# A change to a kernel

A Trainium2 kernel in raw Bass. Each change is traced through the code before it is run; then its result is given, and at the end why.

## The inputs

From the reference program:

~~~python
D_MODEL = 1024
BATCH = 1
SEQ = 512
DEPTH = 1
GRID_W = 64
HEAD_DIM = 64
A_HEADS = D_MODEL // (2 * HEAD_DIM)
A_KV_HEADS = A_HEADS // 4
A_WINDOW = 128
A_BLOCK = 128
B_HEADS = D_MODEL // (2 * HEAD_DIM)
B_KH_MAX = 8
B_KW = 16
D_FF = 4 * D_MODEL
EPS = 1e-6
A_WIDTH = A_HEADS * HEAD_DIM
A_KV_WIDTH = A_KV_HEADS * HEAD_DIM
B_WIDTH = B_HEADS * HEAD_DIM
IN_WIDTH = A_WIDTH + 2 * A_KV_WIDTH + 3 * B_WIDTH + 2 * D_MODEL
DEPTH_2 = 2
N_HEADS = D_MODEL // 128
QK_NOPE_DIM = 64
QK_ROPE_DIM = 32
QK_HEAD_DIM = QK_NOPE_DIM + QK_ROPE_DIM
V_HEAD_DIM = 64
ATTN_WIDTH = N_HEADS * V_HEAD_DIM
Q_LORA_RANK = D_MODEL // 4
KV_LORA_RANK = D_MODEL // 4
ROPE_THETA = 10000.0
Q_BLOCK = 128
FOURIER_WIDTH = D_MODEL // 2
FOURIER_GROUP_DIM = 128
N_FOURIER_GROUPS = FOURIER_WIDTH // FOURIER_GROUP_DIM
N_BRANCHES = 2
NORM_EPS = 1e-6
IN_WIDTH_2 = (Q_LORA_RANK + KV_LORA_RANK + QK_ROPE_DIM + ATTN_WIDTH
            + 2 * FOURIER_WIDTH + N_BRANCHES * D_MODEL)
def setup_inputs(seed=0):
    out = dict(first_inputs(seed))
    for name, value in second_inputs(seed + 1).items():
        if name != "x":
            out[name + "_2"] = value
    return out
def setup_inputs(seed=0):
    import zlib
    import numpy as np
    out = dict(_drawn_inputs(seed))
    spreads = {}
    factors = {'norm_mix': 8.0,
     'b_gate': 8.0,
     'sink': 8.0,
     'rpb': 6.852,
     'norm_mlp': 3.139,
     'norm_final': 2.822,
     'norm_g_2': 4.31,
     'q_latent_g_2': 8.0,
     'kv_latent_g_2': 8.0,
     'w_uq_2': 3.374,
     'q_head_g_2': 8.0,
     'k_head_g_2': 8.0,
     'b_merge_2': 8.0}
    for name, (base, spread) in spreads.items():
        noise = np.random.default_rng([zlib.crc32(name.encode()), seed]).standard_normal(out[name].shape)
        drawn = base * np.exp(spread * noise) if base else spread * noise
        out[name] = __import__('jax').numpy.asarray(drawn.astype(out[name].dtype))
    for name, factor in factors.items():
        out[name] = (out[name] * factor).astype(out[name].dtype)
    return out
~~~

## The kernel

This version passes the check below. Parts that the changes do not touch are left out, as marked.

~~~python
from contextlib import ExitStack
import numpy as np
import concourse.bass as bass
from concourse import mybir
F32 = mybir.dt.float32
F32R = mybir.dt.float32r
ALU = mybir.AluOpType
ACT = mybir.ActivationFunctionType
AX_X = mybir.AxisListType.X
P = 128
SEQ = 512
D = 1024
KT = D // P
TT = SEQ // P
HEADS = 8
HD = 64
HALF = HEADS // 2
D_FF = 4 * D
CHUNKS = D_FF // D
LAYERS = 2
QK = 96
NOPE = 64
ROPE = 32
LAT = 256
GRID_W = 64
KH, KW = 8, 16
EPS = 1e-6
MASKED = -1e30
SLAB = 2048
SCOL = 256
GB = 4
# ... lines 32 to 34 left out
TAB_PAD = 64
TAB_H = (2 * KH - 1) * GRID_W
TAB = 8192
BLOCK = KW
HANG = KW // 2
WINDOW = 2 * BLOCK
B_KEYS = (slice(0, 2), slice(1, 3), slice(2, 4), slice(3, None, -3))
B_CHUNKS = ((0, 2), (1, 3), (1, 3), (2, 4))
B_BIAS = (0, 1, 1, 2)
MASKS = ((HANG, WINDOW, 3 * BLOCK, 0), (0, WINDOW, 2 * BLOCK, BLOCK - HANG), (0, WINDOW - HANG, 0, 3 * BLOCK - HANG))
# ... lines 45 to 52 left out
S_A, S_B, S_N2, S_NF, S_L, SL = 2, 34, 66, 68, 69, 36
U_A, U_B, U_L, UL = 0, 32, 64, 32
AHEAD = 3
LP_MERGE, LP_LAT, LP_HEAD = 0, 2 * KT, 2 * KT + 4
LP_N = LP_HEAD + 2 * QK
PASSES = ((0, 0), (0, 1), (1, 0))
FOURIER = (("dim", 0), ("dim", 1), ("seq", 0), ("dim", 2), ("seq", 1), ("dim", 3), ("seq", 2), ("turn", 0), ("seq", 3))
# ... lines 60 to 66 stand in the diff
        self.k += sum(t[0] * t[1] for t in terms if isinstance(t[0], int))
    def __add__(self, n):
        return Num(self.k + n, *self.terms)
    def __sub__(self, n):
        return self + (-n)
    def __mod__(self, m):
        assert all(per % m == 0 for _, per in self.terms)
        return self.k % m
    def __floordiv__(self, m):
        assert all(per % m == 0 for _, per in self.terms)
        return Num(self.k // m, *((r, per // m) for r, per in self.terms))
    def __mul__(self, m):
        return Num(self.k * m, *((r, per * m) for r, per in self.terms))
    def due(self):
        return self.k > 0
    def value(self):
        v = self.k
        for r, per in self.terms:
            v = r * per + v
        return v
# ... lines 87 to 90 left out
        K = Core()
        K.a, K.out = a, out
# ... lines 93 to 109 left out
def allocate(nc, ctx, K):
    def sb(name, shape, dt):
        return ctx.enter_context(nc.sbuf_tensor(name, shape, dt))
    def semaphore(name):
        return ctx.enter_context(nc.semaphore(name))
    K.lp_all = sb("lp_all", [P, LAYERS, LP_N], F32)
    K.r4 = sb("r4", [P, TT], F32)
    K.v4 = sb("v4", [P, TT], F32)
    K.d4 = sb("d4", [P, TT], F32)
    K.lat_v = sb("lat_v", [P, 2 * TT], F32)
    K.lat_d = sb("lat_d", [P, 2 * TT], F32)
    K.lat_r = sb("lat_r", [P, 2 * TT], F32)
    K.nm = sb("nm", [P, 4], F32)
    raw0 = (nc.sbuf_base + 31) // 32 * 32
    assert raw0 % 2048 == 0
    K.raw = sb("raw", [P, 2, SLAB], F32)
    K.w = sb("w", [P, 2, 2, SLAB], F32R)
    K.x = sb("x", [P, KT, SEQ], F32)
    K.gx = sb("gx", [P, 2, KT, SEQ], F32R)
    K.rstd = sb("rstd", [P, SEQ], F32)
    K.sumsq = sb("sumsq", [P, SEQ], F32)
    K.sq = sb("sq", [P, 2, SEQ], F32)
    K.t = sb("t", [P, 3, SEQ], F32)
    p0 = nc.sbuf_base
    sb("pt_area", [P, 8 * 256], F32)
    a0 = nc.sbuf_base
    assert a0 % 2048 == 0
    sb("arena", [P, 84 * 256], F32)
# ... lines 138 to 143 stand in the diff
    K.hr = sb("hr", [P, 2, TT * HEADS], F32)
    K.gains = sb("gains", [P, 4, KT], F32)
    K.norm_all = sb("norm_all", [P, LAYERS + 1, KT], F32)
    K.norm_next = sb("norm_next", [P, KT], F32)
    K.bg = sb("bg", [P, 2 * KT], F32)
    K.sink = sb("sink", [P, HEADS], F32)
    K.den = sb("den", [P, 4], F32)
    K.rden = sb("rden", [P, 4], F32)
    K.prior = sb("prior", [P, TT], F32)
    K.prior2 = sb("prior2", [P, TT], F32)
    K.zeros = sb("zeros", [P, 1], F32)
    K.spare = sb("spare", [P, 1], F32)
    K.unused = sb("unused", [P, 1], F32)
    def at(name, kb, shape, dt, start=None):
        off = (a0 if start is None else start) + kb * 1024
        return nc.alloc_sbuf_tensor_at(name, shape, dt, offset=int(off))
    pt0 = at("pt0", 0, [P, 2, TT, 2, P], F32R, p0)
    K.pt = {"L": [pt0, at("pt1_l", 0, [P, 2, TT, 2, P], F32R, raw0)]}
    K.pt["A"] = K.pt["B"] = [pt0, at("pt1", 0, [P, 2, TT, 2, P], F32R, raw0 + SLAB * 4)]
    K.hsq = at("hsq", 0, [P, 2, HEADS * QK], F32, p0)
    K.sraw = at("sraw", 0, [P, SCOL + SEQ], F32, p0)
    K.zero = at("zero", 6, [P, TAB // P], F32, p0)
    K.rt = at("rt", 6, [P, 2, 2 * P], F32, p0)
    K.qa = at("qa", 0, [P, 2, HALF, SEQ], F32R)
    K.ka = at("ka", 16, [P, 2, SEQ], F32R)
    K.va = at("va", 20, [P, 2, TT, P], F32R)
    K.qb = at("qb", 24, [P, 2, HALF, SEQ], F32R)
    K.kvb = at("kvb", 40, [P, 2 * 2 * HALF * SEQ], F32R)
    n = 2 * HALF * SEQ
    K.kb = K.kvb[:, 0:n].rearrange("p (h t s) -> p h t s", h=2, t=HALF)
# ... lines 174 to 180 stand in the diff
    K.sumsq_f = at("sumsq_f", 0, [P, SEQ], F32)
    K.sq_f = at("sq_f", 2, [P, 2, SEQ], F32)
    K.xin = at("xin", 24, [P, TT, D], F32)
    K.xout = at("xout", 0, [P, TT, D], F32)
    K.v = at("v", 0, [P, 2, TT, SEQ], F32R)
    K.qk = at("qk", 16, [P, 2, TT, HEADS * QK], F32)
    K.ab = at("ab", 40, [P, 2, 2, TT, SCOL], F32R)
    K.rstd_f = at("rstd_f", 40, [P, SEQ], F32)
    K.qkh = K.ab[:, :, :, :, :].rearrange("p r h t s -> p (r h t s)").rearrange(
        "p (r q h s) -> p r q h s", r=2, q=2, h=2)
    K.u = at("u", 56, [P, 2, 4, SEQ], F32R)
    K.kpe = at("kpe", 78, [P, SEQ], F32)
    K.z = at("z", 72, [P, 4, SEQ], F32)
    K.sw = at("sw", 80, [P, 2, SCOL], F32R)
    K.alt = at("alt", 82, [P, SEQ], F32R)
    K.sig2 = at("sig2", 16, [P, 4, SEQ], F32)
    K.m2 = at("m2", 24, [P, 2, KT, SEQ], F32R)
    K.G = [ctx.enter_context(nc.psum_tensor(f"G{i}", [P, 512], F32)) for i in range(GB)]
# ... lines 199 to 204 stand in the diff
    K.par_in = semaphore("par_in")
    K.ones_ok = semaphore("ones_ok")
    K.zero_ok = semaphore("zero_ok")
    K.tab_zeroed = semaphore("tab_zeroed")
    K.tab_in = semaphore("tab_in")
    K.biasb_ok = semaphore("biasb_ok")
    K.w_hi = semaphore("w_hi")
    K.w_lo = semaphore("w_lo")
    K.group_in = semaphore("group_in")
    K.group_hi = semaphore("group_hi")
    K.group_lo = semaphore("group_lo")
    K.fold_ok = semaphore("fold_ok")
    K.va_full = semaphore("va_full")
    K.pt_zero = semaphore("pt_zero")
    K.tile_full = semaphore("tile_full")
    K.tile_out = semaphore("tile_out")
    K.split_hi = semaphore("split_hi")
    K.split_lo = semaphore("split_lo")
    K.s_full = semaphore("s_full")
    K.s_taken = semaphore("s_taken")
    K.sq_ok = semaphore("sq_ok")
    K.sum_ok = semaphore("sum_ok")
    K.gx_hi = semaphore("gx_hi")
    K.gx_lo = semaphore("gx_lo")
    K.stat_sqrt = semaphore("stat_sqrt")
    K.prior_ok = semaphore("prior_ok")
    K.prior_diag = semaphore("prior_diag")
    K.prior_full = semaphore("prior_full")
    K.prior_taken = semaphore("prior_taken")
    K.gain_ok = semaphore("gain_ok")
    K.next_ok = semaphore("next_ok")
    K.stat_rec = semaphore("stat_rec")
    K.stat_diag = semaphore("stat_diag")
    K.x_fin = semaphore("x_fin")
    K.exp_ok = semaphore("exp_ok")
    K.rden_ok = semaphore("rden_ok")
    K.sink_ok = semaphore("sink_ok")
    K.probs_ok = semaphore("probs_ok")
    K.trans_full = semaphore("trans_full")
    K.pt_hi = semaphore("pt_hi")
    K.pt_lo = semaphore("pt_lo")
    K.pv_done = semaphore("pv_done")
    K.qk_hi = semaphore("qk_hi")
    K.sig_ok = semaphore("sig_ok")
    K.mix_ok = semaphore("mix_ok")
    K.up_sq = semaphore("up_sq")
    K.lp_ok = semaphore("lp_ok")
    K.lat_sq = semaphore("lat_sq")
    K.lat_sum = semaphore("lat_sum")
    K.lat_sqrt = semaphore("lat_sqrt")
    K.lat_rec = semaphore("lat_rec")
    K.k_out = semaphore("k_out")
    K.kpe_ok = semaphore("kpe_ok")
    K.kpe_full = semaphore("kpe_full")
    K.head_sq = semaphore("head_sq")
    K.head_red = semaphore("head_red")
    K.head_v = semaphore("head_v")
    K.head_sqrt = semaphore("head_sqrt")
    K.head_rec = semaphore("head_rec")
    K.head_scaled = semaphore("head_scaled")
    K.rope_ok = semaphore("rope_ok")
    K.qk_ready = semaphore("qk_ready")
    K.pool_ok = semaphore("pool_ok")
    K.out_done = semaphore("out_done")
    K.y_hi = semaphore("y_hi")
    K.ab_hi = semaphore("ab_hi")
    K.w_in_sem = [semaphore(f"slab_in{i}") for i in range(2)]
# ... lines 272 to 277 stand in the diff
    tiles += [(3 + t // 2, t % 2, "q", ("qb", t)) for t in range(HALF)]
    tiles += [(5 + t // 2, t % 2, "k", ("kb", t)) for t in range(HALF)]
# ... lines 280 to 282 left out
IN_ENDS = [F_IN + 1] + [F_IN + 1 + max(i for i, t in enumerate(IN_TILES) if t[0] == j) for j in range(1, 9)]
# ... lines 284 to 299 left out
    if to[0] in ("va", "vb"):
# ... lines 301 to 306 left out
def blocks_of(ap):
    return ap.rearrange("p (r b c) -> p b r c", r=KH, c=BLOCK)
def in_places(to, t, g):
    if to[0] == "kb":
        t, g = [v.rearrange("p (r c) -> p r c", r=KH) for v in (t, g)]
        return [(t[:, :, HANG:], g[:, :, :-HANG]), (t[:, :, 0:HANG], g[:, :, -HANG:])]
    if to[0] == "vb":
        rows = g.rearrange("p (r c) -> p r c", r=KH)
        inner = rows[:, :, HANG:-HANG].rearrange("p r (b c) -> p r b c", c=BLOCK)
        ends = g.rearrange("p (r u c) -> p r u c", r=KH, c=HANG)[:, :, ::1 - GRID_W // HANG]
        return [(blocks(t)[:, :, 1:], inner), (t[:, 0:P].rearrange("p (r u c) -> p r u c", r=KH, c=HANG), ends)]
# ... lines 318 to 324 stand in the diff
        self.scaled = Num(3, (layer, 3))
        self.qk0 = Num(0, (layer, 2 * HEADS))
        self.f0 = Num(F_L + 40, (layer, FL)) if kind == "L" else None
        self.K = K
    def where(self, n):
        h, i = divmod(n, TT)
        lo, hi = {"A": (max(0, i - 1), min(TT, i + 2)), "B": B_CHUNKS[i], "L": (0, TT)}[self.kind]
# ... lines 332 to 334 left out
    def g_qk(self, h):
        return self.g0 + (3 * h - 1 if h < 2 else 4 + 3 * (h - 2))
    def f_qk(self, h, q):
        return self.f0 + (2 * h if h else -1) + q + 1
    def split(self, h, q):
        return self.qk0 + 2 * h + q + 1
# ... lines 341 to 347 left out
    def rows(self, ap):
# ... lines 349 to 359 left out
def program_sync(nc, sp, K):
# ... lines 361 to 370 left out
    def columns(w, c0):
        src = w.rearrange("(k p) n -> p k n", p=P)[:, :, c0] if not isinstance(c0, int) else \
# ... lines 373 to 377 left out
    def k_pe(w):
        src = w.rearrange("(k p) n -> p k n", p=P)[:, :, KPE0:KPE0 + P]
# ... lines 380 to 383 left out
    def qa_rows(i):
        src = a["w_in"][0].rearrange("(k p) n -> p k n", p=P)[:, i * HALF:(i + 1) * HALF, QA0:KVA0]
# ... lines 386 to 389 left out
    def pair(wa, wb, c0, permuted):
        def cols(w):
            return w[:, c0] if not isinstance(c0, int) else w[:, c0:c0 + SCOL]
        def pieces(raw):
# ... lines 394 to 397 left out
            rows = cols(wa).rearrange("(e k p) n -> e p k n", e=2, p=HD)
# ... lines 399 to 401 left out
    for i in range(2):
        c = slice(i * D // 2, (i + 1) * D // 2)
        sp.dma_start(K.xin[:, :, c], xs[:, :, c]).then_inc(K.x_in[i], 16)
    def in_slab(j):
        if j < 2:
            slab(Num(j), qa_rows(j))
        else:
            c0 = [KVA0, QB0, QB0 + SCOL, KB0, KB0 + SCOL, VB0, VB0 + SCOL][j - 2]
            slab(Num(j), columns(a["w_in"][0], c0))
    for j in range(3):
        in_slab(j)
# ... lines 413 to 421 stand in the diff
    for l in range(LAYERS + 1):
        sp.dma_start(K.norm_all[:, l, :], by_feature(a["norm_g_2"][min(l, LAYERS - 1)]),
                     allow_slow_non_contiguous=True).then_inc(K.par_in, 16)
    for l in range(LAYERS):
        for c, n, src in ((LP_MERGE, KT, by_feature(a["b_merge_2"][l, 0])),
                          (LP_MERGE + KT, KT, by_feature(a["b_merge_2"][l, 1])),
                          (LP_LAT, 2, by_feature(a["q_latent_g_2"][l])),
                          (LP_LAT + 2, 2, by_feature(a["kv_latent_g_2"][l]))):
# ... lines 430 to 441 stand in the diff
    for h in range(HEADS):
        if h >= 2:
# ... lines 444 to 456 stand in the diff
            slab(Num(J_MERGE + 3 * i), columns(a["w_in"][0], GA0 + i * SCOL))
            slab(Num(J_MERGE + 3 * i + 1), columns(a["w_in"][0], GB0 + i * SCOL))
# ... lines 459 to 461 left out
    sp.wait_ge(K.split_lo, H_MERGE + KT)
    sp.dma_start(K.sraw[:, 0:SCOL], a["dft_dim"]).then_inc(K.group_in, 16)
    sp.dma_start(K.sraw[:, SCOL:SCOL + SEQ], a["dft_alt"]).then_inc(K.group_in, 16)
    with sp.Fori(0, CHUNKS) as c:
# ... lines 466 to 482 left out
        for k, c0 in enumerate((UF0, UF0 + SCOL, ZF0, ZF0 + SCOL)):
# ... lines 484 to 497 left out
    for t in range(TT):
        sp.wait_ge(K.tile_out, g_end + 2 * t + 2)
        sp.dma_start(os_[:, t, :], K.xout[:, t, :]).then_inc(K.out_done, 16)
    sp.wait_ge(K.out_done, 16 * TT)
def program_pool(nc, pool, K):
    nc.gpsimd.memset(K.zero[:, :], 0.0).then_inc(K.zero_ok, 1)
    nc.gpsimd.memset(K.ones[:, :], 1.0).then_inc(K.ones_ok, 1)
    nc.gpsimd.memset(K.mask[:, 0, 0:HANG], MASKED).then_inc(K.mask_ok, 1)
    nc.gpsimd.memset(K.mask[:, 2, WINDOW - HANG:WINDOW], MASKED).then_inc(K.mask_ok, 1)
    def sums(norm):
        for k in range(1, KT):
            pool.wait_ge(K.sq_ok, (norm * KT + k + 1).value())
            if (norm * (KT - 1) + k - 1).due():
                pool.wait_ge(K.sum_ok, (norm * (KT - 1) + k - 1).value())
            nc.gpsimd.tensor_tensor(K.sumsq[:, :], K.sumsq[:, :], K.sq[:, k % 2, :], ALU.add).then_inc(K.sum_ok, 1)
# ... lines 513 to 546 stand in the diff
            v = K.qk[:, q, t, :].rearrange("p (h c) -> p h c", h=HEADS)[:, :, c0:QK]
            nc.gpsimd.tensor_tensor(v, v, g.unsqueeze(1).broadcast_to([P, HEADS, QK - c0]),
                                    ALU.mult).then_inc(K.qk_ready, 1)
    def rotate(l, q, i):
# ... lines 551 to 553 left out
        x1, x2 = x[:, :, :, NOPE:NOPE + half], x[:, :, :, NOPE + half:QK]
        cos = K.rope[:, ts, 0:half].unsqueeze(2).broadcast_to([P, 2, HEADS, half])
# ... lines 556 to 562 left out
        nc.gpsimd.tensor_tensor(ra, x1, cos, ALU.mult).then_inc(K.rope_ok, 1)
        nc.gpsimd.tensor_tensor(rb, x2, sin, ALU.mult).then_inc(K.rope_ok, 1)
        nc.gpsimd.tensor_tensor(rc, x1, sin, ALU.mult).then_inc(K.rope_ok, 1)
        nc.gpsimd.tensor_tensor(x2, x2, cos, ALU.mult).then_inc(K.rope_ok, 1)
        pool.wait_ge(K.rope_ok, (r + 4).value())
        nc.gpsimd.tensor_tensor(x1, ra, rb, ALU.subtract).then_inc(K.rope_ok, 1)
        nc.gpsimd.tensor_tensor(x2, x2, rc, ALU.add).then_inc(K.rope_ok, 1)
    def silu_f(l, t):
        pool.wait_ge(K.sig_ok, (sig_num(l, t) + 1).value())
        nc.gpsimd.tensor_tensor(K.z[:, t, :], K.z[:, t, :], sig_f(K, t), ALU.mult).then_inc(K.pool_ok, 1)
    sums(Num(0))
    pool.wait_ge(K.tab_zeroed, 16)
# ... lines 575 to 583 stand in the diff
    sums(Num(1))
    for k in range(1, KT):
        for i, (total, square) in enumerate(((K.sumsq_f, K.sq_f), (K.sumsq, K.sq))):
# ... lines 587 to 590 left out
            nc.gpsimd.tensor_tensor(total[:, :], total[:, :], square[:, k % 2, :], ALU.add).then_inc(K.sum_ok, 1)
    for l in range(LAYERS):
        for i, (one, two) in enumerate(((K.sq[:, 0, :], K.sq[:, 1, :]), (K.hsq[:, 0, 0:SEQ], K.hsq[:, 1, 0:SEQ]))):
            pool.wait_ge(K.lat_sq, Num(2 * i + 2, (l, 4)).value())
            nc.gpsimd.tensor_tensor(one, one, two, ALU.add).then_inc(K.lat_sum, 1)
        pool.wait_ge(K.prior_taken, Num(1, (l, 1)).value())
        pool.wait_ge(K.tile_out, Num(G_L + 5, (l, GL)).value())
        for k in range(KT):
            nc.gpsimd.tensor_tensor(K.x[:, k, :], K.x[:, k, :], K.gains[:, 2, k:k + 1].broadcast_to([P, SEQ]),
                                    ALU.mult).then_inc(K.x_fin, 1)
        for k in range(KT):
            pool.wait_ge(K.x_fin, Num(k + 1, (l, 2 * KT)).value())
            nc.gpsimd.tensor_tensor(K.x[:, k, :], K.x[:, k, :], K.rstd_f[:, :], ALU.mult).then_inc(K.x_fin, 1)
# ... lines 604 to 610 left out
        for t in range(HALF):
            pool.wait_ge(K.sig_ok, (sig_num(l, 4 + t) + 1).value())
            nc.gpsimd.tensor_tensor(K.sq[:, t % 2, :], K.sq[:, t % 2, :], K.t[:, t % 3, :],
                                    ALU.mult).then_inc(K.pool_ok, 1)
            pool.wait_ge(K.pool_ok, Num(4 + 2 * t + 1, (l, 12)).value())
            nc.gpsimd.tensor_tensor(K.t[:, t % 3, :], K.sq[:, t % 2, :], K.z[:, t, :],
                                    ALU.mult).then_inc(K.pool_ok, 1)
# ... lines 618 to 624 left out
def program_act(nc, act, K):
    a = K.a
    act.dma_start(K.ident[:, :], a["ident"]).then_inc(K.ident_in, 16)
    act.dma_start(K.gains[:, 0, :], by_feature(a["norm_mix"][0]), allow_slow_non_contiguous=True).then_inc(K.gain_in, 16)
    def split(j, used, n=SLAB):
        act.wait_ge(K.w_in_sem[j % 2], ((j // 2 + 1) * 64).value())
        if used.due():
            act.wait_ge(K.tile_full, used.value())
        nc.scalar.activation(K.w[:, j % 2, 0, 0:n], K.raw[:, j % 2, 0:n], ACT.Copy).then_inc(K.w_hi, 1)
# ... lines 634 to 640 left out
    def norm_tile(norm, k, gains, ready):
        act.wait_ge(K.tile_out, ready.value())
# ... lines 643 to 646 left out
        nc.scalar.activation(K.gx[:, 0, k, :], K.x[:, k, :], ACT.Copy,
                             scale=gains[:, k:k + 1]).then_inc(K.gx_hi, 1)
    def final_tile(k, ready):
        act.wait_ge(K.tile_out, ready.value())
# ... lines 651 to 655 left out
        nc.scalar.activation(K.sq[:, k % 2, :] if k else K.sumsq[:, :], K.x[:, k, :], ACT.Square,
                             scale=gain).then_inc(K.sq_ok, 1)
        nc.scalar.activation(K.gx[:, 0, k, :], K.x[:, k, :], ACT.Copy,
                             scale=K.gains[:, 3, k:k + 1]).then_inc(K.gx_hi, 1)
    def stat(norm, s):
        act.wait_ge(K.s_taken, (s + 1).value())
        nc.scalar.activation(K.d4[:, :], K.v4[:, :], ACT.Sqrt).then_inc(K.stat_sqrt, 1)
    def hi(dst, src):
        nc.scalar.activation(dst, src, ACT.Copy).then_inc(K.split_hi, 1)
# ... lines 665 to 672 stand in the diff
            _, _, _, lo, hi_ = A.where(n)
            width = A.first() + (hi_ - lo) * P
            act.wait_ge(K.s_taken, (S + n + 1).value())
            if (U + n - 2).due():
                act.wait_ge(K.trans_full, (U + n - 2).value())
            nc.scalar.activation(K.t[:, n % 3, 0:width], K.sq[:, n % 2, 0:width], ACT.Exp, bias=K.nm[:, n % 4:n % 4 + 1],
                                 scale=-1.0, accum_out=K.den[:, n % 4:n % 4 + 1]).then_inc(K.exp_ok, 1)
        def out_hi(h):
            act.wait_ge(K.pv_done, A.pairs(2 * h + 1).value())
# ... lines 682 to 684 left out
            nc.scalar.activation(A.rows(q[r, 0, t, :]), A.in_order(K.G[A.g_out(h) % GB][r, :]), ACT.Copy).then_inc(K.y_hi, 1)
# ... lines 686 to 689 left out
        for n in range(HEADS * TT):
# ... lines 691 to 699 left out
            if A.pairs(m - 2).due():
                act.wait_ge(K.pv_done, A.pairs(m - 2).value())
            nc.scalar.activation(K.pt[A.kind][m % 2][:, 0, lo:hi_, e, :],
                                 K.T[(U + n) % 2][:, 0:(hi_ - lo) * P].rearrange("p (k c) -> p k c", c=P),
                                 ACT.Copy).then_inc(K.pt_hi, 1)
# ... lines 705 to 708 left out
    def sigmoid(dst, src, bias=0.0):
        nc.scalar.activation(dst, src, ACT.Sigmoid, bias=bias).then_inc(K.sig_ok, 1)
    def merge(sig, dst, bias, j, g, f, mix, pair_, first=None):
        for b in range(2):
# ... lines 713 to 715 left out
            for k in range(2):
                col = b * KT + 2 * pair_ + k
# ... lines 718 to 732 left out
    for k, (j, _, form, to) in enumerate(IN_TILES):
# ... lines 734 to 756 left out
    def chunk(c, last=False):
# ... lines 758 to 776 left out
    for l in range(LAYERS):
# ... lines 778 to 783 left out
        for k in range(4):
            if k == 0:
                split(j + 2, f + 2, KT * P)
            act.wait_ge(K.tile_out, (g + k + 1).value())
            nc.scalar.activation(squares[k], K.t[:, k % 3, :], ACT.Square).then_inc(K.lat_sq, 1)
            nc.scalar.activation(K.u[:, 0, k, :], K.t[:, k % 3, :], ACT.Copy,
                                 scale=K.lp[:, LP_LAT + k:LP_LAT + k + 1]).then_inc(K.split_hi, 1)
# ... lines 791 to 795 left out
        for t in range(TT):
            for half in range(2):
                k = 2 * t + half
                act.wait_ge(K.tile_out, (g + 12 + k + 1).value())
                hi(K.v[:, 0, t, half * SCOL:(half + 1) * SCOL], K.t[:, k % 3, 0:SCOL])
        for i in range(4):
            if i != 2:
                split(j + 6 + i, f + 20 + 2 * i)
            for k in range(2 * i, 2 * i + 2):
                for n in HEAD_SQUARES[k]:
                    q, t = divmod(n, TT)
                    act.wait_ge(K.tile_out, (g + (4, 12)[q] + 2 * t + 2).value())
# ... lines 808 to 810 left out
                if k == HEAD_ROOT:
                    act.wait_ge(K.head_v, Num(1, (l, 1)).value())
# ... lines 813 to 819 stand in the diff
                else:
                    act.wait_ge(K.tile_out, (g + 20 + k + 1).value())
# ... lines 822 to 824 left out
        for stage, grp in FOURIER:
# ... lines 826 to 829 left out
            if stage == "dim":
                for half in range(2):
                    act.wait_ge(K.tile_full, (f + gi + 1).value())
                    c = ab_columns(half)
                    nc.scalar.activation(K.ab[:, grp % 2, 0, 2 * half:2 * half + 2, c],
                                         K.G[(g + gi) % GB][:, :].rearrange("p (t c) -> p t c", t=2)[:, :, c],
                                         ACT.Copy).then_inc(K.ab_hi, 1)
# ... lines 837 to 840 left out
            else:
                act.wait_ge(K.tile_out, (g + gi + 1).value())
# ... lines 843 to 848 left out
        for i in range(2):
            split(j + 11 + i, f + 56 + 2 * i)
            for t in range(2 * i, 2 * i + 2):
                act.wait_ge(K.pool_ok, Num(4 + 2 * t - 2, (l, 12)).value())
                act.wait_ge(K.tile_out, (g + 64 + t + 1).value())
# ... lines 854 to 866 left out
def program_vector(nc, dve, K):
    def split(j, n=SLAB):
        dve.wait_ge(K.w_hi, (j + 1).value())
        s = j % 2
        nc.vector.tensor_tensor(K.w[:, s, 1, 0:n], K.raw[:, s, 0:n], K.w[:, s, 0, 0:n].bitcast(F32),
                                ALU.subtract).then_inc(K.w_lo, 1)
# ... lines 873 to 881 left out
    def lo_gain(dst, src, gain, hi, done):
        nc.vector.scalar_tensor_tensor(out=dst, in0=src, scalar=gain, in1=hi.bitcast(F32), op0=ALU.mult,
                                       op1=ALU.subtract).then_inc(done, 1)
# ... lines 885 to 889 left out
    def psum(g):
        return K.G[g % GB]
    def normed(dst, g, f, scale=1.0, to=("",)):
        full(f)
        places = zip(in_places(to, dst, psum(g)[:, :]), in_places(to, dst, K.rstd[:, :]))
        for (dst, src), (_, rstd) in places:
# ... lines 896 to 909 left out
    def stat(norm, s):
        dve.wait_ge(K.s_full, (s + 1).value())
        nc.vector.tensor_scalar(K.v4[:, :], K.S[s % 2][:, 0:TT], 1.0 / D, EPS, ALU.mult, ALU.add).then_inc(K.s_taken, 1)
        dve.wait_ge(K.stat_sqrt, (norm + 1).value())
        rsqrt(K.r4[:, :], K.d4[:, :], K.v4[:, :], K.stat_rec, norm * 4)
    def diagonal(tile, r, done):
        nc.vector.tensor_tensor(tile.rearrange("p (t c) -> p t c", t=TT), K.ident[:, :].unsqueeze(1).broadcast_to([P, TT, P]),
                                r.unsqueeze(2).broadcast_to([P, TT, P]), ALU.mult).then_inc(done, 1)
# ... lines 918 to 924 left out
    def layer_stat(l, s, meanwhile):
# ... lines 926 to 929 left out
        nc.vector.tensor_tensor(K.prior2[:, :], K.prior[:, :], K.prior[:, :], ALU.mult).then_inc(K.prior_ok, 1)
        dve.wait_ge(K.s_full, (s + 1).value())
        dve.wait_ge(K.prior_ok, Num(2, (l, 4)).value())
        nc.vector.scalar_tensor_tensor(out=K.v4[:, :], in0=K.S[s % 2][:, 0:TT], scalar=1.0 / D, in1=K.prior2[:, :],
                                       op0=ALU.mult, op1=ALU.mult).then_inc(K.s_taken, 1)
        dve.wait_ge(K.s_taken, (s + 1).value())
        nc.vector.tensor_scalar(K.v4[:, :], K.v4[:, :], EPS, None, ALU.add).then_inc(K.prior_ok, 1)
# ... lines 937 to 939 left out
        nc.vector.tensor_tensor(K.r4[:, :], K.r4[:, :], K.prior[:, :], ALU.mult).then_inc(K.prior_ok, 1)
# ... lines 941 to 943 left out
        dve.wait_ge(K.prior_full, Num(1, (l, 1)).value())
        nc.vector.tensor_copy(K.rstd_f[:, :], K.T[1][:, :]).then_inc(K.prior_taken, 1)
# ... lines 946 to 953 stand in the diff
        def scores(n):
            h = n // TT
            t, e, i, b0, b1 = A.where(n)
            c = slice(A.first(), A.first() + (b1 - b0) * P)
            first, scale = 3.0e38, -1.0
# ... lines 959 to 966 left out
            if A.kind == "A":
# ... lines 968 to 970 left out
                head = e * HALF + t
                first = K.sink[:, head:head + 1]
# ... lines 973 to 979 stand in the diff
                scale = K.hr[:, 0, i * HEADS + h:i * HEADS + h + 1]
            if A.kind != "L":
                dve.wait_ge(K.s_full, (S + n + 1).value())
            nc.vector.tensor_tensor_reduce(K.sq[:, n % 2, c], K.S[(S + n) % 2][:, 0:(b1 - b0) * P], bias, scale, first,
                                           ALU.add, ALU.min, K.nm[:, n % 4:n % 4 + 1]).then_inc(K.s_taken, 1)
# ... lines 985 to 988 left out
        def out(h):
# ... lines 990 to 992 left out
            if A.kind == "L":
                dve.wait_ge(K.pv_done, A.pairs(2 * h + 1).value())
                nc.vector.tensor_copy(K.z[r, t, :], psum(g)[r, :]).then_inc(K.tile_out, 1)
# ... lines 996 to 998 left out
            nc.vector.tensor_tensor(A.rows(q[r, 1, t, :]), A.in_order(psum(g)[r, :]), A.rows(q[r, 0, t, :]).bitcast(F32),
                                    ALU.subtract).then_inc(K.tile_out, 1)
        def low(n):
# ... lines 1002 to 1004 left out
            nc.vector.tensor_tensor(K.pt[A.kind][m % 2][:, 1, b0:b1, e, :],
                                    K.T[(U + n) % 2][:, 0:(b1 - b0) * P].rearrange("p (k c) -> p k c", c=P),
                                    K.pt[A.kind][m % 2][:, 0, b0:b1, e, :].bitcast(F32), ALU.subtract).then_inc(K.pt_lo, 1)
# ... lines 1008 to 1029 left out
    def merge(sig, dst, j, g, f, h, mix, sig0, pair_, first=None):
# ... lines 1031 to 1040 left out
        for k in range(2):
            for b in range(2):
# ... lines 1043 to 1046 left out
                nc.vector.tensor_tensor(s, psum(g + n)[:, :], s, ALU.mult).then_inc(K.tile_out, 1)
# ... lines 1048 to 1050 left out
    for k in range(KT + 1):
        if k < KT:
            full(Num(F_X + k))
            nc.vector.tensor_copy(K.x[:, k, :], psum(Num(G_X + k))[:, :]).then_inc(K.tile_out, 1)
# ... lines 1055 to 1061 left out
    def in_lo(k):
        _, _, form, to = IN_TILES[k]
        src = K.T[turns(k) % 2][:, :] if form == "turn" else K.t[:, k % 3, :]
        lo(in_dest(K, to, 1), in_shape(to, src), in_dest(K, to, 0), Num(H_IN + k))
    last = -1
    for k, (j, _, form, to) in enumerate(IN_TILES):
# ... lines 1068 to 1078 left out
        if k:
            in_lo(k - 1)
    in_lo(len(IN_TILES) - 1)
# ... lines 1082 to 1089 stand in the diff
    for i in range(4):
        merge(K.sig1, K.big, Num(J_MERGE + 3 * i), Num(G_MERGE + 8 * i), Num(F_MERGE + 8 * i),
              Num(H_MERGE + 2 * i), Num(2 * i), Num(4 * i), i)
    def residual(k, g, f):
        full(f)
        nc.vector.tensor_tensor(K.x[:, k, :], psum(g)[:, :], K.x[:, k, :], ALU.add).then_inc(K.tile_out, 1)
    for i in range(4):
        split(Num(J_OUT + i + 1))
# ... lines 1098 to 1104 left out
    nc.vector.tensor_tensor(K.gains[:, 3, :], K.gains[:, 2, :], K.norm_all[:, 0, :], ALU.mult).then_inc(K.gain_ok, 1)
    def chunk(c, last=False):
        def up_lo(k):
            lo(K.big[:, 1, k, :], K.sq[:, k % 2, :], K.big[:, 0, k, :], Num(H_MLP + k, (c, 8)))
        for i in range(8):
            for k in range(2 * i, 2 * i + 2):
                g, f = Num(G_MLP + k, (c, 16)), Num(F_MLP + k, (c, 16))
                if i < 4:
                    full(f)
                    nc.vector.scalar_tensor_tensor(out=K.t[:, k % 3, :], in0=psum(g)[:, :], scalar=0.0, in1=K.rstd[:, :],
                                                   op0=ALU.max, op1=ALU.mult).then_inc(K.tile_out, 1)
# ... lines 1116 to 1135 left out
    for l in range(LAYERS):
# ... lines 1137 to 1181 left out
        for t in range(TT):
            for half in range(2):
# ... lines 1184 to 1186 left out
                src = psum(g + k)[:, :].rearrange("p (h c) -> p h c", h=n)
# ... lines 1188 to 1198 left out
        def fold(k):
# ... lines 1200 to 1206 left out
            nc.vector.tensor_tensor(folded[:, half + 1:SEQ], u[:, 1:half], u[:, :half:-1],
                                    ALU.subtract).then_inc(K.fold_ok, 1)
        def u_lo(k):
            lo(K.u[:, 1, k, :], K.sq[:, k % 2, :], K.u[:, 0, k, :], h + 12 + k)
        def head_roots():
            dve.wait_ge(K.head_sqrt, Num(1, (l, 1)).value())
            rsqrt(K.hr[:, :, :], K.hd_[:, :, :], K.hs[:, :, :], K.head_rec, Num(0, (l, 4)))
            nc.vector.tensor_scalar(K.hr[:, 0, :], K.hr[:, 0, :], -float(QK) ** -0.5, None, ALU.mult).then_inc(K.head_scaled, 1)
        def key_scale(i):
# ... lines 1216 to 1218 left out
            nc.vector.tensor_tensor(v, v, r.unsqueeze(2).broadcast_to([P, 2 * HEADS, QK]),
                                    ALU.mult).then_inc(K.head_scaled, 1)
        for i in range(4):
            if i != 2:
                split(j + 6 + i)
            for k in range(2 * i, 2 * i + 2):
                for n in HEAD_SQUARES[k]:
                    dve.wait_ge(K.head_sq, Num(n + 1, (l, 2 * TT)).value())
                    nc.vector.tensor_reduce(K.hs[:, n // TT, (n % TT) * HEADS:(n % TT + 1) * HEADS],
                                            K.hsq[:, n % 2, :].rearrange("p (h c) -> p h c", h=HEADS), AX_X,
                                            ALU.add).then_inc(K.head_red, 1)
                if k == HEAD_ROOT - 1:
                    dve.wait_ge(K.head_red, Num(2 * TT, (l, 2 * TT)).value())
                    nc.vector.tensor_scalar(K.hs[:, :, :], K.hs[:, :, :], 1.0 / QK, EPS, ALU.mult, ALU.add).then_inc(K.head_v, 1)
                if i < 2:
# ... lines 1234 to 1237 left out
                    normed(K.t[:, k % 3, :], g + 20 + k, f + 20 + k)
                    if k:
                        fold(k - 1)
# ... lines 1241 to 1249 stand in the diff
                if k == HEAD_ROOT:
                    head_roots()
# ... lines 1252 to 1256 left out
        for stage, grp in FOURIER:
            if (stage, grp) == ("seq", 0):
                split(j + 10)
            if stage == "dim":
                for half in range(2):
# ... lines 1262 to 1265 left out
                    nc.vector.tensor_tensor(part[:, 1], psum(g + gi)[:, :].rearrange("p (t c) -> p t c", t=2)[:, :, c],
                                            part[:, 0].bitcast(F32), ALU.subtract).then_inc(K.tile_out, 1)
# ... lines 1268 to 1271 left out
            else:
# ... lines 1273 to 1276 left out
                nc.vector.tensor_tensor(K.t[:, (grp + 2) % 3, :], psum(g + gi)[:, :], K.z[:, grp, :],
                                        ALU.mult).then_inc(K.tile_out, 1)
# ... lines 1279 to 1311 left out
def program_pe(nc, pe, K):
# ... lines 1313 to 1345 left out
    def stat_sum(norm, s, sums=K.sumsq):
        pe.wait_ge(K.sum_ok, (norm * (KT - 1) + KT - 1).value())
        if (s - 1).due():
            pe.wait_ge(K.s_taken, (s - 1).value())
        for t in range(TT):
            mm = nc.tensor.matmul(K.S[s % 2][:, t:t + 1], sums[:, t * P:(t + 1) * P], K.ones[:, 0:1],
                                  start=True, stop=True)
        mm.then_inc(K.s_full, 1)
# ... lines 1354 to 1466 left out
    def in_turn(k):
        pe.wait_ge(K.tile_out, G_IN + k + 1)
# ... lines 1469 to 1474 left out
    for k, (j, m, form, to) in enumerate(IN_TILES):
# ... lines 1476 to 1484 left out
    pe.wait_ge(K.pt_zero, 2)
    attention(Heads(K, "A"))
    attention(Heads(K, "B"))
    def heads_ready():
        pe.wait_ge(K.tile_out, G_B + HEADS)
# ... lines 1490 to 1495 left out
    def chunk(c, **first):
        eight(Num(J_MLP, (c, 8)), Num(G_MLP, (c, 16)), gx, **first)
        eight(Num(J_MLP + 4, (c, 8)), Num(G_MLP + 8, (c, 16)), big, split_ready(Num(H_MLP, (c, 8))))
# ... lines 1499 to 1506 stand in the diff
        for k in range(4):
            slab_ready(j + k // 2)
# ... lines 1509 to 1515 stand in the diff
                stat_spread(norm - 1, s)
        slab_ready(j + 2)
# ... lines 1518 to 1522 left out
        for i, sums in enumerate((K.sq[:, 0, :], K.hsq[:, 0, 0:SEQ])):
# ... lines 1524 to 1600 left out
def constants():
# ... lines 1602 to 1606 left out
    col = np.arange(GRID_W)
    start = np.clip(col - KW // 2, 0, GRID_W - KW)
    near = ((col[None, :] >= start[:, None]) & (col[None, :] < start[:, None] + KW))[::-1]
    c["mask"] = np.tile(np.where(near, f(0), f(MASKED)), (2, 1)).astype(f)
# ... lines 1611 to 1634 left out
~~~

## The check

Each version is built for the chip and then run in the instruction-level simulator with its race detector on. The run must end, and the outputs must be finite and agree with the reference within bounds. A version can fail by a data race, a semaphore race, a deadlock, NaN or inf, wrong values, a read of memory that it has not written, or a refusal by the build. The simulator fills memory that was never written with NaN and refuses most reads of bytes that still belong to an earlier tile.

## Change 1, to the kernel above

~~~diff
--- before.py
+++ after.py
@@ -60,7 +60,7 @@
 HEAD_SQUARES = ((0, 1), (2, 3), (4, 5), (6, 7), (), (), (), ())
 HEAD_ROOT = 4
 KEY_SCALE = {5: 0, 6: 1}
-PAR_DMAS = 6 + 3 * KH + LAYERS * 7
+PAR_DMAS = 6 + LAYERS * 9
 class Num:
     def __init__(self, k, *terms):
         self.k, self.terms = k, tuple(t for t in terms if not isinstance(t[0], int))
@@ -138,6 +138,7 @@
     K.ident = sb("ident", [P, P], F32)
     K.ones = sb("ones", [P, P], F32)
     K.rope = sb("rope", [P, TT, ROPE], F32)
+    K.head_gain = sb("head_gain", [P, 2, 4], F32)
     K.lp = sb("lp", [P, LP_N], F32)
     K.hs = sb("hs", [P, 2, TT * HEADS], F32)
     K.hd_ = sb("hd_", [P, 2, TT * HEADS], F32)
@@ -174,7 +175,7 @@
     K.vb = K.kvb[:, n:2 * n].rearrange("p (h t s) -> p h t s", h=2, t=TT)
     K.big = K.kvb[:, :].rearrange("p (h t s) -> p h t s", h=2, t=KT)
     K.mask = at("mask", 72, [P, 3, WINDOW], F32)
-    K.rawb = at("rawb", 72.5, [P, KH, WINDOW], F32)
+    K.rawb = [at(f"rawb{i}", kb, [P, KH, WINDOW], F32) for i, kb in enumerate((72.5, 83))]
     K.biasa = at("biasa", 74, [P, 2, 3 * P], F32)
     K.biasb = at("biasb", 77, [P, 2, 3, KH * WINDOW], F32)
     K.sig1 = at("sig1", 74, [P, 4, SEQ], F32)
@@ -199,6 +200,7 @@
     K.S = [ctx.enter_context(nc.psum_tensor(f"S{i}", [P, 512], F32)) for i in range(2)]
     K.T = [ctx.enter_context(nc.psum_tensor(f"T{i}", [P, 512], F32)) for i in range(2)]
     K.tab = nc.dram_tensor("bias_table", (TAB,), F32).ap()
+    K.rows = nc.dram_tensor("bias_rows", (BLOCK * HEADS * (2 * KH - 1) * WINDOW,), F32).ap()
     K.x_in = [semaphore(f"x_in{i}") for i in range(2)]
     K.ident_in = semaphore("ident_in")
     K.gain_in = semaphore("gain_in")
@@ -272,6 +274,8 @@
     K.biasa_in = [semaphore(f"biasa_in{i}") for i in range(2)]
     K.biasb_in = semaphore("biasb_in")
     K.mask_ok = semaphore("mask_ok")
+    K.mask_in = semaphore("mask_in")
+    K.rows_in = semaphore("rows_in")
 def in_tiles():
     tiles = [(1, t, "q", ("qa", t)) for t in range(HALF)]
     tiles += [(2, 1, "turn", ("va", 0)), (2, 0, "k", ("ka", 0))]
@@ -318,7 +322,7 @@
     return [(t, g)]
 class Heads:
     def __init__(self, K, kind, layer=0):
-        self.kind = kind
+        self.kind, self.layer = kind, layer
         self.u0 = {"A": Num(U_A), "B": Num(U_B), "L": Num(U_L, (layer, UL))}[kind]
         self.s0 = {"A": Num(S_A), "B": Num(S_B), "L": Num(S_L + 4, (layer, SL))}[kind]
         self.g0 = {"A": Num(G_A), "B": Num(G_B), "L": Num(G_L + 40, (layer, GL))}[kind]
@@ -413,9 +417,8 @@
     for i, gain in ((1, a["norm_mlp"][0]), (2, a["norm_final"])):
         sp.dma_start(K.gains[:, i, :], by_feature(gain), allow_slow_non_contiguous=True).then_inc(K.par_in, 16)
     for v, (x0, x1, row, col) in enumerate(MASKS):
-        for r in range(KH):
-            sp.dma_start(K.mask[r * BLOCK:(r + 1) * BLOCK, v, x0:x1],
-                         a["mask"][row:row + BLOCK, col:col + x1 - x0]).then_inc(K.par_in, 16)
+        near = bass.AP(a["mask"].tensor, row * GRID_W + col, [[0, KH], [GRID_W, BLOCK], [1, x1 - x0]])
+        sp.dma_start(K.mask[:, v, x0:x1], near).then_inc(K.mask_in, 16)
     sp.dma_start(K.bg[:, :], by_feature(a["b_gate"][0]), allow_slow_non_contiguous=True).then_inc(K.par_in, 16)
     sp.dma_start(K.sink[:, :], a["sink"][0].partition_broadcast(P)).then_inc(K.par_in, 16)
     sp.dma_start(K.rope[:, :, :], a["rope"].rearrange("(t p) c -> p t c", p=P)).then_inc(K.par_in, 16)
@@ -430,12 +433,27 @@
             sp.dma_start(K.lp_all[:, l, c:c + n], src, allow_slow_non_contiguous=True).then_inc(K.par_in, 16)
         for c, g in ((LP_HEAD, a["q_head_g_2"]), (LP_HEAD + QK, a["k_head_g_2"])):
             sp.dma_start(K.lp_all[:, l, c:c + QK], g[l].partition_broadcast(P)).then_inc(K.par_in, 16)
+        for q, g in enumerate((a["q_head_g_2"], a["k_head_g_2"])):
+            sp.dma_start(K.head_gain[0:NOPE, q, l:l + 1], g[l][0:NOPE].rearrange("(k p) -> p k", p=NOPE),
+                         allow_slow_non_contiguous=True).then_inc(K.par_in, 16)
     sp.wait_ge(K.zero_ok, 1)
     sp.dma_start(K.tab.rearrange("(p n) -> p n", p=P), K.zero[:, :]).then_inc(K.tab_zeroed, 16)
     sp.wait_ge(K.tab_zeroed, 16)
     rows = K.tab[TAB_PAD:TAB_PAD + HEADS * TAB_H].rearrange("(r c) -> r c", c=GRID_W)
     sp.dma_start(rows[:, 0:2 * KW - 1], a["rpb"][0].rearrange("h r c -> (h r) c")).then_inc(K.tab_in, 16)
-    for j in range(3, 9):
+    in_slab(3)
+    sp.wait_ge(K.tab_in, 16)
+    shifted = bass.AP(K.tab.tensor, TAB_PAD - HANG, [[1, BLOCK], [GRID_W, HEADS * (2 * KH - 1)], [1, WINDOW]])
+    sp.dma_start(K.rows.rearrange("(c r x) -> c r x", c=BLOCK, x=WINDOW), shifted).then_inc(K.rows_in, 16)
+    def bias_rows(h):
+        per = (2 * KH - 1) * WINDOW
+        src = bass.AP(K.rows.tensor, h * per, [[WINDOW, KH], [HEADS * per, BLOCK], [1, KH * WINDOW]])
+        sp.dma_start(K.rawb[h % 2][:, :, :], src).then_inc(K.biasb_in, 16)
+    in_slab(4)
+    sp.wait_ge(K.rows_in, 16)
+    for h in range(2):
+        bias_rows(h)
+    for j in range(5, 9):
         in_slab(j)
     slab(Num(J_MERGE), columns(a["w_in"][0], GA0))
     slab(Num(J_MERGE + 1), columns(a["w_in"][0], GB0))
@@ -444,13 +462,9 @@
             sp.wait_ge(K.s_taken, S_A + TT * (h - 1))
         head = (h % 2) * HALF + h // 2
         sp.dma_start(K.biasa[:, h % 2, :], a["alibi"][head]).then_inc(K.biasa_in[h % 2], 16)
-    sp.wait_ge(K.tab_in, 16)
-    for h in range(HEADS):
-        if h:
-            sp.wait_ge(K.biasb_ok, 3 * h)
-        for r in range(KH):
-            src = bass.AP(K.tab.tensor, TAB_PAD + h * TAB_H + r * GRID_W - HANG, [[1, BLOCK], [GRID_W, KH], [1, WINDOW]])
-            sp.dma_start(K.rawb[r * BLOCK:(r + 1) * BLOCK, :, :], src).then_inc(K.biasb_in, 16)
+    for h in range(2, HEADS):
+        sp.wait_ge(K.biasb_ok, 3 * (h - 1))
+        bias_rows(h)
     sp.wait_ge(K.pv_done, HEADS * TT)
     for i in range(4):
         if i:
@@ -513,34 +527,36 @@
     def probabilities(A):
         for n in range(HEADS * TT):
             _, _, _, lo, hi = A.where(n)
-            if A.kind == "B" and n % TT == 0 and n // TT + 1 < HEADS:
-                masked(n // TT + 1)
             c = slice(A.first(), A.first() + (hi - lo) * P)
             pool.wait_ge(K.rden_ok, (A.u0 + n + 1).value())
             p = K.t[:, n % 3, c]
             nc.gpsimd.tensor_tensor(p, p, K.rden[:, n % 4:n % 4 + 1].broadcast_to([P, (hi - lo) * P]),
                                     ALU.mult).then_inc(K.probs_ok, 1)
-            if A.kind == "B" and n == 1:
-                for i, (chunk, e) in enumerate(((0, 1), (3, 0))):
-                    pool.wait_ge(K.pv_done, HEADS * TT // 2 - 1 + i)
-                    nc.gpsimd.memset(K.pt["B"][i][:, :, chunk, e, :].bitcast(F32), 0.0).then_inc(K.pt_zero, 1)
-    def masked(h):
-        pool.wait_ge(K.biasb_in, 16 * KH * (h + 1))
-        pool.wait_ge(K.mask_ok, 2)
+            if A.kind == "B":
+                if n == 1:
+                    clear_b(0)
+                if n == 3:
+                    clear_b(1)
+                if n // TT + 1 >= 2 and n // TT + 1 < HEADS and n % TT < 3:
+                    masked(n // TT + 1, n % TT)
+    def clear_b(i):
+        pool.wait_ge(K.pv_done, HEADS * TT // 2 - 1 + i)
+        nc.gpsimd.memset(K.pt["B"][i][:, :, 3 * i, 1 - i, :].bitcast(F32), 0.0).then_inc(K.pt_zero, 1)
+    def masked(h, v):
+        pool.wait_ge(K.biasb_in, 16 * (h + 1))
         if h >= 2:
             pool.wait_ge(K.s_taken, S_B + TT * (h - 1))
-        raw = K.rawb[:, :, :].rearrange("p r (o c) -> p o r c", c=BLOCK)
-        for v in range(3):
-            near = K.mask[:, v, :].rearrange("p (o c) -> p o c", c=BLOCK).unsqueeze(2).broadcast_to([P, 2, KH, BLOCK])
-            nc.gpsimd.tensor_tensor(K.biasb[:, h % 2, v, :].rearrange("p (o r c) -> p o r c", r=KH, c=BLOCK), raw, near,
-                                    ALU.add).then_inc(K.biasb_ok, 1)
+        raw = K.rawb[h % 2][:, :, :].rearrange("p r (o c) -> p o r c", c=BLOCK)
+        near = K.mask[:, v, :].rearrange("p (o c) -> p o c", c=BLOCK).unsqueeze(2).broadcast_to([P, 2, KH, BLOCK])
+        nc.gpsimd.tensor_tensor(K.biasb[:, h % 2, v, :].rearrange("p (o r c) -> p o r c", r=KH, c=BLOCK), raw, near,
+                                ALU.add).then_inc(K.biasb_ok, 1)
     def mixed(sig, h0, g0):
         for m in range(2):
             pool.wait_ge(K.tile_out, (g0 + 4 + 2 * m + 2).value())
             pool.wait_ge(K.split_lo, (h0 + m - 1).value())
             nc.gpsimd.tensor_tensor(K.t[:, m, :], sig[:, m, :], sig[:, 2 + m, :], ALU.add).then_inc(K.mix_ok, 1)
     def gain(l, q):
-        c0 = q * NOPE
+        c0 = NOPE
         g = K.lp[:, LP_HEAD + q * QK + c0:LP_HEAD + (q + 1) * QK]
         for t in range(TT):
             pool.wait_ge(K.head_sq, Num(TT * q + t + 1, (l, 2 * TT)).value())
@@ -575,9 +591,12 @@
     nc.gpsimd.memset(K.pt["A"][0][:, :, 2, 0, :].bitcast(F32), 0.0).then_inc(K.pt_zero, 1)
     pool.wait_ge(K.w_lo, J_MERGE + 1)
     nc.gpsimd.memset(K.pt["A"][1][:, :, 1, 1, :].bitcast(F32), 0.0).then_inc(K.pt_zero, 1)
+    pool.wait_ge(K.mask_ok, 2)
+    pool.wait_ge(K.mask_in, 16 * len(MASKS))
+    for h in range(2):
+        for v in range(3):
+            masked(h, v)
     probabilities(Heads(K, "A"))
-    pool.wait_ge(K.par_in, 16 * PAR_DMAS)
-    masked(0)
     probabilities(Heads(K, "B"))
     for i in range(4):
         mixed(K.sig1, Num(H_MERGE + 2 * i), Num(G_MERGE + 8 * i))
@@ -665,8 +684,8 @@
     def qk_hi(A, h):
         for q in range(2):
             act.wait_ge(K.tile_full, A.f_qk(h, q).value())
-            nc.scalar.activation(K.qkh[0:QK, h % 2, q, 0, :], K.G[(A.g_qk(h) + q) % GB][0:QK, :],
-                                 ACT.Copy).then_inc(K.qk_hi, 1)
+            nc.scalar.activation(K.qkh[0:QK, h % 2, q, 0, :], K.G[(A.g_qk(h) + q) % GB][0:QK, :], ACT.Copy,
+                                 scale=1.0 if q else K.head_gain[0:QK, 0, A.layer:A.layer + 1]).then_inc(K.qk_hi, 1)
     def attention(A):
         U, S = A.u0, A.s0
         def exps(n):
@@ -813,7 +832,7 @@
                     nc.scalar.activation(K.hd_[:, :, :], K.hs[:, :, :], ACT.Sqrt).then_inc(K.head_sqrt, 1)
                 if i < 2:
                     for m in {0: (), TT - 1: (TT - 2, TT - 1)}.get(k, (k - 1,)):
-                        if m == TT - 1:
+                        if k == TT - 1 and m == TT - 2:
                             split(j + 8, f + 24)
                         act.wait_ge(K.fold_ok, Num(m + 1, (l, TT)).value())
                         hi(K.u[:, 0, m, :], K.sq[:, m % 2, :])
@@ -946,8 +965,8 @@
     def qk_lo(A, h):
         for q in range(2):
             dve.wait_ge(K.qk_hi, A.split(h, q).value())
-            nc.vector.tensor_tensor(K.qkh[0:QK, h % 2, q, 1, :], psum(A.g_qk(h) + q)[0:QK, :],
-                                    K.qkh[0:QK, h % 2, q, 0, :].bitcast(F32), ALU.subtract).then_inc(K.tile_out, 1)
+            lo_gain(K.qkh[0:QK, h % 2, q, 1, :], psum(A.g_qk(h) + q)[0:QK, :],
+                    1.0 if q else K.head_gain[0:QK, 0, A.layer:A.layer + 1], K.qkh[0:QK, h % 2, q, 0, :], K.tile_out)
     def attention(A, first=None):
         U, S = A.u0, A.s0
         total = HEADS * TT
@@ -973,7 +992,7 @@
                 if i < 2:
                     nc.vector.tensor_copy(K.sq[:, n % 2, 0:1], first)
             elif A.kind == "B":
-                dve.wait_ge(K.biasb_ok, 3 * (h + 1))
+                dve.wait_ge(K.biasb_ok, 3 * h + B_BIAS[i] + 1)
                 bias = K.biasb[:, h % 2, B_BIAS[i], :]
             else:
                 bias = K.zeros[:, :].broadcast_to([P, SEQ])
@@ -1082,8 +1101,10 @@
     dve.wait_ge(K.par_in, 16 * PAR_DMAS)
     nc.vector.tensor_scalar(K.sink[:, :], K.sink[:, :], -1.0, None, ALU.mult).then_inc(K.sink_ok, 1)
     nc.vector.memset(K.zeros[:, :], 0.0).then_inc(K.sink_ok, 1)
-    both = [K.lp_all[:, :, LP_HEAD + q * QK:LP_HEAD + q * QK + NOPE] for q in range(2)]
-    nc.vector.tensor_tensor(both[0], both[0], both[1], ALU.mult).then_inc(K.sink_ok, 1)
+    nc.vector.memset(K.head_gain[NOPE:QK, 0, :], 1.0)
+    nc.vector.tensor_tensor(K.head_gain[0:NOPE, 0, 0:LAYERS], K.head_gain[0:NOPE, 0, 0:LAYERS],
+                            K.head_gain[0:NOPE, 1, 0:LAYERS],
+                            ALU.mult).then_inc(K.sink_ok, 1)
     dve.wait_ge(K.sink_ok, 3)
     attention(Heads(K, "A"))
     attention(Heads(K, "B"))
@@ -1241,9 +1262,9 @@
                     if k > 1:
                         u_lo(k - 2)
                     if k == TT - 1:
+                        split(j + 8)
                         fold(k)
                         u_lo(k - 1)
-                        split(j + 8)
                         u_lo(k)
                 else:
                     normed(K.z[:, k - 4, :], g + 20 + k, f + 20 + k)
@@ -1499,8 +1520,6 @@
     chunk(0, ready=norm_ready(Num(KT)), norm=(Num(1), Num(S_N2)))
     with pe.Fori(1, CHUNKS) as c:
         chunk(c)
-    stat_sum(Num(3), Num(S_NF), K.sumsq_f)
-    pe.wait_ge(K.group_lo, 1)
     for l in range(LAYERS):
         j, g, f, h, s = (Num(n, (l, per)) for n, per in ((J_L, JL), (G_L, GL), (F_L, FL), (H_L, HL), (S_L, SL)))
         norm = Num(3, (l, 1))
@@ -1509,7 +1528,11 @@
             fm(g + k, wcol(j + k // 2, k % 2), gx,
                ready=norm_ready(Num(2 * KT, (l, KT))) if k == 0 else None)
             if k == 0:
+                if l == 0:
+                    stat_sum(Num(3), Num(S_NF), K.sumsq_f)
+                    pe.wait_ge(K.group_lo, 1)
                 stat_sum(norm, s)
+            if k == (1 if l == 0 else 0):
                 pe.wait_ge(K.prior_diag, Num(1, (l, 1)).value())
                 nc.tensor.matmul(K.T[1][:, :], K.ones[:, :], K.sq[:, 1, :], start=True, stop=True).then_inc(K.prior_full, 1)
             if k == 1:
~~~

### Trace

1. Hunks in order.
 - `PAR_DMAS` becomes `6 + LAYERS * 9`.
 - New `K.head_gain` [P,2,4].
 - `K.rawb` becomes two buffers at 72.5 and 83 KB.
 - New DRAM `K.rows`; new semaphores `mask_in`, `rows_in`.
 - `Heads` keeps `layer`.
 - The 24 mask DMAs become 3 on `mask_in`.
 - SP gains 4 `head_gain` DMAs, a `K.tab`→`K.rows` copy, `bias_rows(0)` and `(1)` early, and the rest later.
 - Pool: `masked(h, v)` is split by v, heads 0 and 1 are masked before attention A, `clear_b` is split out, and `gain` covers only the rope columns.
 - ACT `qk_hi` and DVE `qk_lo` apply `head_gain`; the `split(j + 8)` positions move.
 - DVE waits `biasb_ok` per variant.
 - PE moves `stat_sum(Num(3), ...)` and the `group_lo` wait after the first `fm` of layer 0; the prior matmul goes to k == 1 there.

2. `par_in` count: gains 2, bg, sink and rope 3, norm_all 3, and per layer 4 + 2 + 2 = 8, so 16. The total is 24, and 6 + 18 = 24. This closes.

3. Masks: v=0 reads rows 48..63, columns 0..23, into columns 8..31, and the two memsets fill the hanging columns. `[[0, KH], [GRID_W, BLOCK], [1, x1 - x0]]` repeats 16 rows 8 times, matching partition r*16+c. Pool waits `mask_in` at 48, the full sum of three DMAs, so no partial count matters.

4. Arena: mask 72 to 72.375, rawb0 72.5 to 73.5, biasa 74 to 77, biasb 77 to 83, rawb1 83 to 84; the arena is 84 KB. `alt` at 82..84 overlaps rawb1, but its source `sraw` is loaded only after `split_lo` reaches `H_MERGE + KT`, past attention B. Closed on the printed lines.

5. Bias addressing: `shifted` starts at 64-8=56; its last element is 56+15+119*64+31=7718, below 8192. `K.rows` holds 16*120*32=61440 elements. `bias_rows(h)` reads h*480 + r*32 + c*3840 + y, and with y = k*32+x that is row h*15+r+k of shift c. The old source was `TAB_PAD + h * TAB_H + r * GRID_W - HANG` plus c + k*64 + x, the same element. `tab_in` and `rows_in` are each waited at 16 before the dependent copy. The DMAs pair [128,8,32] with [8,16,256]: counts agree, and whether the builder takes unequal dims is not settled by a printed line.

6. Is `biasb_in` sound? SP runs
 `for h in range(2):` / `bias_rows(h)`
 with no wait between, and each ends `.then_inc(K.biasb_in, 16)`. Pool runs `masked(0, 0)` with `pool.wait_ge(K.biasb_in, 16 * (h + 1))`, which is 16. Both DMAs can be in flight, writing `rawb[0]` and `rawb[1]`, on one semaphore. The Trainium skill's DMA page says that a DMA's 16 is made of separate per-engine increments, that completion is not FIFO per issuing engine, and that two in-flight DMAs sharing one semaphore can let an intermediate wait pass early. So 16 can be met by increments of DMA 1 while part of DMA 0 is outstanding.

7. Does some other wait order DMA 0 before Pool's read? Pool has passed `w_lo` at `J_MERGE + 1`, `mask_ok` 2 and `mask_in` 48. The slab of `J_MERGE` is issued after the bias DMAs on SP. SP waits on `biasb_in` nowhere in the printed lines. In the old text the next head's DMAs followed `biasb_ok` at 3*h, and the wait was for the entire `16 * KH * (h + 1)` batch, so heads never overlapped. The suspicion stands. It repeats at h=4: SP issues after `biasb_ok` 9, which proves only that `masked(2)` finished, while DMA 3 may be outstanding and Pool waits 64 for it. Two-deep streams elsewhere, `w_in_sem`, `biasa_in` and `x_in`, use one semaphore per slot.

8. Buffer reuse: bias DMA h into `rawb[h % 2]` waits `biasb_ok` 3*(h-1), so `masked(h-2)` has read it. `masked(h, ...)` waits `s_taken` at S_B+4(h-1), so head h-2's reads of `biasb[h % 2]` are over. Both close.

9. Deadlock over `biasb_ok`? Pool n=4 emits `masked(2,0)` after waiting `rden_ok` of tile 4. DVE `scores(8)` needs 7. With `AHEAD = 3`, scores(8) would belong with tile 5, after rden(4); scores(11) needs 9, given at pool n=6, before rden(8). The driving loop is left out, so this rests on AHEAD alone. `clear_b(1)` at n=3 waits `pv_done` 16, the last A pair, which needs no B work; no cycle appears.

10. `head_gain`: rows 0..63 are loaded under `par_in`, waited by DVE. The memset of rows 64..95 has no increment of its own, but the next DVE instruction increments `sink_ok`, and the two touch different partitions. VectorE is strict FIFO by the skill; later DVE increments on the way to `qk_hi` cover it. Columns 2 and 3 stay unread by `A.layer`. `lo_gain` has one PSUM input and an SBUF [96,1] scalar, which is legal. The nope gains product moves from `lp_all` to the transposed rows 0..63, and `gain` with `c0 = NOPE` handles rope; the arithmetic is unchanged.

11. Moved split: ACT at k=3 now emits `split(j + 8)` before `hi` of u 2. DVE at k=3 runs fold(2), u_lo(1), `split(j + 8)`, fold(3), u_lo(2), u_lo(3). u_lo(1) needs ACT's m=1 from the k=2 trip, and fold(2) precedes the split, so the engines agree in order.

12. PE: the final `stat_sum` follows one `fm`, with `norm_ready` and `slab_ready` waits in front of it. The S order 68 then 69 is kept. Whether DVE takes slab j's split before waiting on `s_full` lies in left-out lines.

13. Weighing: the printed fault is step 6, a 16-count wait that increments of two unordered DMAs can meet; it is present from Pool's first `masked(0, 0)`, before attention A. Stale bias data would be a consequence of it. The unequal DMA shapes and the hidden DVE order are lesser, unsettled risks. The forecast is that the detector reports a semaphore race on `biasb_in`.

Verdict before the run: it fails with a semaphore race (chance of passing: 22 in 100).

### Result

The version failed with a semaphore race.

~~~text
SemaphoreRace: Pool (I-641) waits for semaphore $174 biasb_in >= 16, which can be met by SP (I-139) (incremented it to 16) and also by SP (I-140) (incremented it to 32): on hardware the wait may pass after either.
~~~

## Trying a fix

Step 6 of the trace found this fault. The wait `biasb_in >= 16` of Pool (I-641) is `masked(0, 0)`; SP (I-139) and SP (I-140) are `bias_rows(0)` and `bias_rows(1)`. Step 7's remedy, one semaphore per `rawb` slot, also covers its repeat at later heads.

~~~diff
--- before.py
+++ after.py
@@ -273,5 +273,5 @@
     K.w_in_sem = [semaphore(f"slab_in{i}") for i in range(2)]
     K.biasa_in = [semaphore(f"biasa_in{i}") for i in range(2)]
-    K.biasb_in = semaphore("biasb_in")
+    K.biasb_in = [semaphore(f"biasb_in{i}") for i in range(2)]
     K.mask_ok = semaphore("mask_ok")
     K.mask_in = semaphore("mask_in")
@@ -449,5 +449,5 @@
         per = (2 * KH - 1) * WINDOW
         src = bass.AP(K.rows.tensor, h * per, [[WINDOW, KH], [HEADS * per, BLOCK], [1, KH * WINDOW]])
-        sp.dma_start(K.rawb[h % 2][:, :, :], src).then_inc(K.biasb_in, 16)
+        sp.dma_start(K.rawb[h % 2][:, :, :], src).then_inc(K.biasb_in[h % 2], 16)
     in_slab(4)
     sp.wait_ge(K.rows_in, 16)
@@ -544,5 +544,5 @@
         nc.gpsimd.memset(K.pt["B"][i][:, :, 3 * i, 1 - i, :].bitcast(F32), 0.0).then_inc(K.pt_zero, 1)
     def masked(h, v):
-        pool.wait_ge(K.biasb_in, 16 * (h + 1))
+        pool.wait_ge(K.biasb_in[h % 2], 16 * (h // 2 + 1))
         if h >= 2:
             pool.wait_ge(K.s_taken, S_B + TT * (h - 1))
~~~

Head h is increment h // 2 + 1 on its slot's semaphore. SP issues it only after `biasb_ok` reaches 3 * (h - 1), when `masked(h - 2)` has passed its wait on that semaphore, so one DMA per semaphore is in flight. One semaphore is added, numbered near 174 of 256. No wait is lengthened, so no deadlock is added. The remaining risk is a second fault hidden by this one, chiefly in the moved PE sums or splits, whose partners are partly left out. Chance of passing: 77 in 100.

The patched version passed the check.

The pass confirms that one semaphore per `rawb` slot removes the race on `biasb_in`; it does not test each hunk alone, and the patched version was not run on a chip. The patch cures the fault: both early loads may still be in flight, and nothing of the change is given up. The forecast's "SP issues it only after `biasb_ok` reaches 3 * (h - 1)" holds from head 2; heads 0 and 1 have no such wait.

## Why change 1 failed

A wait for at least a count that a DMA has still to meet is safe from a later increment only if that increment is ordered after the wait, or after the increments that the wait counted. The Trainium skill's DMA page gives the mechanism: a DMA's 16 is a sum of separate engine completions. Before the change, SP's own wait on `biasb_ok` put the loads of each head after the first behind Pool's wait for the head before. By that page the shared count does not show on a chip that `rawb[0]` is filled when Pool reads it. Whether the completions of the later slab loads, which Pool's earlier wait on `w_lo` depends on, would cover that load rests on left-out lines.

The trace in hindsight. The forecast was right. Steps 6 and 7 decided it: the first found the pair and the value, and the second found that SP waits on `biasb_in` nowhere in the printed lines.

Step 5's doubt about unequal DMA dims is settled for the build and simulator, since the patched version keeps that access pattern. Steps 9 and 12 rested on left-out lines; the patched version keeps both orders and ran to the end.

To carry over. When a single buffer filled by DMA becomes two filled ahead, check whether two DMAs on one semaphore can now be in flight at a wait for less than their sum. If so, give each slot its own semaphore, wait for the sum, or order the second load after the wait.
